# A change to a kernel

A Trainium2 kernel in Tile for eight cores. Each change is traced through the code before it is run; then its result is given, and at the end why.

## The inputs

From the reference program:

~~~python
D_MODEL = 1024
BATCH = 1
SEQ = 512
DEPTH = 1
CTX_LEN = 256
GRID_W = 64
W_R = 1280
H_R = 5
BW = W_R // H_R
LRU_C = 8.0
CONV_R = 4
CONV_R_LEFT = 2
W_G = 1024
H_G = 8
GC = W_G // H_G
CHUNK = 128
D_FF = 2816
N_MOD = 6
EPS = 1e-6
OFF_RX = 0
OFF_RG = OFF_RX + W_R
OFF_U = OFF_RG + W_R
OFF_V = OFF_U + W_G
OFF_GR = OFF_V + W_G
OFF_GG = OFF_GR + D_MODEL
N_IN = OFF_GG + D_MODEL
kernel_name = "hybrid_rglru_gmlp_convffn_diffusion_block"
_first_inputs = setup_float32
_narrow_inputs = setup_float32
~~~

The reference program's inputs, by name, type and shape, before any split over the cores:

~~~text
x: bfloat16 [1, 512, 1024]
c: bfloat16 [1, 1024]
ctx: bfloat16 [1, 256, 1024]
c_ctx: bfloat16 [1024]
w_mod: bfloat16 [1, 1024, 6144]
b_mod: bfloat16 [1, 6144]
g_norm1: bfloat16 [1, 1024]
w_in: bfloat16 [1, 1024, 6656]
conv_w: bfloat16 [1, 4, 1280]
conv_b: bfloat16 [1, 1280]
lru_lam: bfloat16 [1, 2, 1280]
lru_wa: bfloat16 [1, 2, 5, 256, 256]
lru_ba: bfloat16 [1, 2, 1280]
lru_wx: bfloat16 [1, 2, 5, 256, 256]
lru_bx: bfloat16 [1, 2, 1280]
g_v: bfloat16 [1, 1024]
w_s: bfloat16 [1, 8, 128, 128]
b_s: bfloat16 [1, 128, 8]
w_pr: bfloat16 [1, 1280, 1024]
w_pg: bfloat16 [1, 1024, 1024]
w_out: bfloat16 [1, 1024, 1024]
g_norm2: bfloat16 [1, 1024]
w_up: bfloat16 [1, 1024, 5632]
ffn_conv_w: bfloat16 [1, 3, 3, 2816]
ffn_conv_b: bfloat16 [1, 2816]
w_down: bfloat16 [1, 2816, 1024]
g_final: bfloat16 [1024]
~~~

## The kernel

This version passes the check below.

~~~python
from concourse import mybir
import concourse.bass as bass
from concourse.libnrt import PhysicalAddress, get_dma_mask_from_physical, logical_to_physical_core_id
from concourse.masks import make_identity
BF = mybir.dt.bfloat16
F32 = mybir.dt.float32
AF = mybir.ActivationFunctionType
OP = mybir.AluOpType
ET = mybir.EngineType
GROUP = [list(range(8))]
HEAD_SRC = [0, 2, 4, 5, 7]
EPS = 1e-6
NLE = "natural_log_exp_and_others"
UORD = (0, 2, 1, 3)
def input_shard_spec():
    return {}
def kernel(tc, ins, outs):
    nc = tc.nc
    out = outs[0]
    V, S, G, T, SY = nc.vector, nc.scalar, nc.gpsimd, nc.tensor, nc.sync
    def send(dst, src, name, **kw):
        with tc.collective(replica_groups=GROUP, shared_outs=[dst], sems=1) as cc:
            (recv,) = cc.sems
            n = cc.remote_dma_broadcast_einops(dst, src, remote_sem=recv, **kw)
            cc.wait_inc(recv, n, acquire=[dst])
    with (tc.sbuf_pool(name="sb", bufs=1) as sb, tc.psum_pool(name="ps", bufs=1) as ps,
          tc.manual_schedule(engines={ET.SP, ET.Activation, ET.PE, ET.DVE, ET.Pool})):
        def t(shape, dt, name, tag=None):
            return sb.tile(shape, dt, name=name, tag=tag or name)
        def bank(name):
            return ps.tile([128, 512], F32, name=name, tag="one", bufs=3)
        def bankb(name):
            return ps.tile([128, 1024], BF, name=name, tag="aux", bufs=1)
        def aux(name):
            return ps.tile([128, 512], F32, name=name, tag="aux", bufs=1)
        def big(name):
            return ps.tile([128, 1024], F32, name=name, tag="big", bufs=2)
        crow = t([16, 128], BF, "crow")
        rows = t([56, 128], BF, "rows")
        rows2 = t([17, 128], BF, "rows2")
        ident = t([128, 128], BF, "ident")
        r8 = lambda v: v.rearrange("(k p) -> k p", p=128)
        S.dma_start(out=crow[0:8, :], in_=r8(ins["c"][0]))
        S.dma_start(out=crow[8:16, :], in_=r8(ins["c_ctx"]))
        S.dma_start(out=rows[0:48, :], in_=r8(ins["b_mod"][0]))
        S.dma_start(out=rows[48:56, :], in_=r8(ins["g_norm1"][0]))
        S.preload_act_table_set(NLE)
        def index(eng):
            p = eng.snap(eng.partition_id(), min_val=0, max_val=7)
            h = nc.s_assert_within(eng.snap((p * 5) >> 3), 0, 4, skip_runtime_bounds_check_because="core index is below 8")
            return p, h
        pid, head = index(SY)
        make_identity(nc, ident[:])
        pidg, headg = index(G)
        lrow = t([11, 256], BF, "lrow")
        frow = t([10, 352], BF, "frow")
        bsrow = t([1, 128], BF, "bsrow")
        wsq = t([128, 128], BF, "wsq")
        hs_ = bass.ds(headg * 256, 256)
        G.dma_start(out=lrow[0:4, :], in_=ins["conv_w"][0][:, hs_])
        G.dma_start(out=lrow[4:5, :], in_=ins["conv_b"][0:1, hs_])
        G.dma_start(out=lrow[5:7, :], in_=ins["lru_lam"][0][:, hs_])
        G.dma_start(out=lrow[7:9, :], in_=ins["lru_ba"][0][:, hs_])
        G.dma_start(out=lrow[9:11, :], in_=ins["lru_bx"][0][:, hs_])
        wmA = t([128, 8, 256], BF, "wmA", "W4")
        wmB = t([128, 8, 512], BF, "wmB", "W8")
        xc = t([128, 6, 1024], BF, "xc", "X12")
        xo = t([64, 1024], BF, "xo")
        wr = t([128, 8, 1024], BF, "wr", "W16")
        wa = t([128, 2, 2, 256], BF, "wa")
        wx = t([128, 2, 2, 256], BF, "wx")
        wpr = t([128, 10, 1024], BF, "wpr", "W20")
        wpg = t([128, 8, 1024], BF, "wpg", "P16")
        wmod = ins["w_mod"][0].rearrange("(k p) n -> p k n", p=128)
        win = ins["w_in"][0].rearrange("(k p) n -> p k n", p=128)
        for k in range(0, 8, 4):
            SY.dma_start(out=wmA[:, k:k + 4, :], in_=wmod[:, k:k + 4, bass.ds(pid * 256, 256)])
        for i in range(4):
            SY.dma_start(out=xc[:, 2 + i, :], in_=ins["x"][0][i * 128:(i + 1) * 128, :])
        onesb = t([128, 128], BF, "onesb")
        V.memset(onesb[:], 1.0)
        epst = t([128, 1], F32, "epst")
        V.memset(epst[:], EPS)
        eps4 = t([128, 1], F32, "eps4")
        V.memset(eps4[:], 4 * EPS)
        qt = t([128, 1], F32, "qt")
        V.memset(qt[:], 0.25)
        pxp = [t([128, 776], BF, f"pxp{i}") for i in range(2)]
        for i in range(2):
            V.memset(pxp[i][:], 0.0)
        def warm(n, mov):
            p = bank("warm")
            for j in range(n):
                T.matmul(p[:], onesb[:], mov, start=(j == 0), stop=(j == n - 1))
        warm(4, pxp[0][:, 0:512])
        pc = bankb("pc")
        T.transpose(pc[:, 0:16], crow[:], ident[0:16, 0:16])
        e1 = t([128, 16], F32, "e1")
        S.activation(e1[:], pc[:, 0:16], AF.Exp, scale=-1.0)
        V.tensor_scalar(e1[:], e1[:], 1.0, None, OP.add)
        V.reciprocal(e1[:], e1[:])
        sc = t([128, 2, 8], BF, "sc")
        V.tensor_tensor(sc[:].rearrange("p a b -> p (a b)"), pc[:, 0:16], e1[:], OP.mult)
        def modcol(dst, w, blk, ncol):
            for k in range(8):
                T.matmul(dst, w[:, k, blk * 128:(blk + 1) * 128], sc[:, 0:ncol, k], start=(k == 0), stop=(k == 7))
        warm(4, pxp[0][:, 0:512])
        pm = bank("pm")
        for m in range(2):
            modcol(pm[:, 2 * m:2 * m + 2], wmA, m, 2)
        mA = t([128, 4], F32, "mA")
        V.tensor_copy(mA[:], pm[:, 0:4])
        V.tensor_copy(wr[:, 0, 0:1], mA[:, 0:1])
        gA = t([128, 16, 2], F32, "gA")
        send(gA[:].rearrange("p (r j) c -> p r (j c)", j=2), mA[:], "gA", repeat="R p f -> S p R f")
        prow = bankb("prow")
        T.transpose(prow[:, 0:56], rows[:], ident[0:56, 0:56])
        for i in range(2):
            T.transpose(prow[:, 64 + 12 * i:75 + 12 * i], lrow[:, i * 128:(i + 1) * 128], ident[0:11, 0:11])
        cols = t([128, 73], F32, "cols")
        lcol = t([128, 2, 12], F32, "lcol")
        warm(7, pxp[0][:, 0:512])
        G.dma_start(out=rows2[0:8, :], in_=r8(ins["g_norm2"][0]))
        G.dma_start(out=rows2[8:16, :], in_=r8(ins["g_final"]))
        G.dma_start(out=rows2[16:17, :], in_=ins["g_v"][0:1, bass.ds(pidg * 128, 128)])
        G.dma_start(out=frow[0:9, :], in_=ins["ffn_conv_w"][0].rearrange("a b c -> (a b) c")[:, bass.ds(pidg * 352, 352)])
        G.dma_start(out=frow[9:10, :], in_=ins["ffn_conv_b"][0:1, bass.ds(pidg * 352, 352)])
        G.dma_start(out=wsq[:], in_=ins["w_s"][0][bass.ds(pidg, 1)].rearrange("o a b -> (o a) b"))
        G.dma_start(out=bsrow[:], in_=ins["b_s"][0][:, bass.ds(pidg, 1)].rearrange("a o -> o a"), allow_slow_non_contiguous=True)
        gpad = [t([128, 10, 66], BF, f"gpad{i}") for i in range(3)]
        for i in range(3):
            G.memset(gpad[i][:], 0.0)
        for k in range(0, 8, 4):
            SY.dma_start(out=wr[:, k:k + 4, 0:256], in_=win[:, k:k + 4, bass.ds(head * 256, 256)])
        for i in range(2):
            SY.dma_start(out=xc[:, i, :], in_=ins["ctx"][0][i * 128:(i + 1) * 128, :])
        for k in range(0, 8, 4):
            SY.dma_start(out=wr[:, k:k + 4, 512:640], in_=win[:, k:k + 4, bass.ds(pid * 128 + 3584, 128)])
        for d in range(2):
            SY.dma_start(out=wa[:, d], in_=ins["lru_wa"][0][d, bass.ds(head, 1)].rearrange("o (k p) j -> p (o k) j", p=128))
            SY.dma_start(out=wx[:, d], in_=ins["lru_wx"][0][d, bass.ds(head, 1)].rearrange("o (k p) j -> p (o k) j", p=128))
        for k in range(0, 8, 4):
            SY.dma_start(out=wr[:, k:k + 4, 640:768], in_=win[:, k:k + 4, bass.ds(pid * 128 + 2560, 128)])
        SY.dma_start(out=xo[:], in_=ins["x"][0][bass.ds(pid * 64, 64), :])
        for k in range(0, 8, 4):
            SY.dma_start(out=wr[:, k:k + 4, 768:1024], in_=win[:, k:k + 4, bass.ds(pid * 256 + 4608, 256)])
        for k in range(0, 8, 4):
            SY.dma_start(out=wr[:, k:k + 4, 256:512], in_=win[:, k:k + 4, bass.ds(head * 256 + 1280, 256)])
        for k in range(0, 8, 2):
            SY.dma_start(out=wmB[:, k:k + 2, :], in_=wmod[:, k:k + 2, bass.ds(pid * 512 + 2048, 512)])
        for k in range(8):
            SY.dma_start(out=wpg[:, k, :], in_=ins["w_pg"][0][k * 128:(k + 1) * 128, :])
        for k in range(10):
            SY.dma_start(out=wpr[:, k, :], in_=ins["w_pr"][0][k * 128:(k + 1) * 128, :])
        ss = t([128, 6], F32, "ss")
        rs1 = t([128, 6], F32, "rs1")
        xs = t([128, 6, 1024], BF, "xs", "X16")
        def square(i, eng):
            if eng is S:
                S.activation(xs[:, i, :], xc[:, i, :], AF.Square, accum_out=ss[:, i:i + 1])
            else:
                V.scalar_tensor_tensor(xs[:, i, :], xc[:, i, :], 1.0, xc[:, i, :], OP.mult, OP.mult, accum_out=ss[:, i:i + 1])
        def rstd(i):
            s = slice(i, i + 2)
            S.activation(rs1[:, s], ss[:, s], AF.Ln, scale=1.0 / 1024, bias=epst[:])
            S.activation(rs1[:, s], rs1[:, s], AF.Exp, scale=-0.5)
        def scale(i):
            V.tensor_scalar(xs[:, i, :], xc[:, i, :], rs1[:, i:i + 1], None, OP.mult)
        square(2, S)
        square(3, V)
        rstd(2)
        square(4, S)
        V.tensor_copy(cols[:, 0:56], prow[:, 0:56])
        V.tensor_copy(lcol[:, :, 0:11], prow[:, 64:88].rearrange("p (a b) -> p a b", a=2)[:, :, 0:11])
        square(5, V)
        scale(2)
        scale(3)
        rstd(4)
        cdiag = t([128, 8, 128], BF, "cdiag")
        for j in range(4):
            for i in range(2):
                G.tensor_scalar(cdiag[:, 2 * j + i, :], ident[:], lcol[:, i, j:j + 1], None, OP.mult)
        scale(4)
        scale(5)
        hT = t([128, 8, 768], BF, "hT", "W12")
        phx = [ps.tile([128, 2, 512], BF, name=f"phx{j}", tag="big" if j % 2 else "one", bufs=2 if j % 2 else 3) for j in range(4)]
        for i in range(4):
            for k in range(8):
                T.transpose(phx[k // 2][:, k % 2, i * 128:(i + 1) * 128], xs[:, 2 + i, k * 128:(k + 1) * 128], ident[:])
        s1 = t([128, 2, 8], F32, "s1")
        V.tensor_tensor(gA[:], gA[:], cols[:, 0:16].unsqueeze(2).to_broadcast([128, 16, 2]), OP.add)
        for c in range(2):
            V.scalar_tensor_tensor(s1[:, c, :], gA[:, 8:16, c], 1.0, cols[:, 48:56], OP.add, OP.mult)
        def evac_x(k):
            dst, src = hT[:, k, 256:768], phx[k // 2][:, k % 2, :]
            if (k // 2) % 2 == 0:
                S.activation(dst, src, AF.Identity, scale=s1[:, 0, k:k + 1], bias=gA[:, k, 0:1])
            else:
                V.tensor_scalar(dst, src, s1[:, 0, k:k + 1], gA[:, k, 0:1], OP.mult, OP.add)
        square(0, S)
        KO = (0, 2, 1, 3, 4, 6, 5, 7)
        for k in KO:
            evac_x(k)
        square(1, V)
        rstd(0)
        scale(0)
        scale(1)
        prx = [bank(f"prx{i}") for i in range(2)]
        for n, k in enumerate(KO):
            for i in range(2):
                T.matmul(prx[i][:], wr[:, k, i * 128:(i + 1) * 128], hT[:, k, 256:768], start=(n == 0), stop=(n == 7))
        phc = [ps.tile([128, 4, 256], BF, name=f"phc{j}", tag="big", bufs=2) for j in range(2)]
        for i in range(2):
            for k in range(8):
                T.transpose(phc[k // 4][:, k % 4, i * 128:(i + 1) * 128], xs[:, i, k * 128:(k + 1) * 128], ident[:])
        S.copy(pxp[0][:, 261:773], prx[0][:])
        V.tensor_copy(pxp[1][:, 261:773], prx[1][:])
        for k in (0, 4, 1, 5, 2, 6, 3, 7):
            dst, src = hT[:, k, 0:256], phc[k // 4][:, k % 4, :]
            if k < 4:
                S.activation(dst, src, AF.Identity, scale=s1[:, 1, k:k + 1], bias=gA[:, k, 1:2])
            else:
                V.tensor_scalar(dst, src, s1[:, 1, k:k + 1], gA[:, k, 1:2], OP.mult, OP.add)
        xr = [t([128, 1024], BF, f"xr{i}") for i in range(2)]
        pcx = []
        for i in range(2):
            p = bank(f"pcx{i}")
            for j in range(4):
                T.matmul(p[:], cdiag[:, 2 * j + i, :], pxp[i][:, 259 + j:771 + j], start=(j == 0), stop=(j == 3))
            pcx.append(p)
        prc = [big(f"prc{i}") for i in range(2)]
        for i in range(2):
            for k in range(8):
                T.matmul(prc[i][:, 0:256], wr[:, k, i * 128:(i + 1) * 128], hT[:, k, 0:256], start=(k == 0), stop=(k == 7))
        sp = t([128, 2, 2], F32, "sp")
        ab = t([128, 2, 2], F32, "ab")
        S.activation(ab[:], lcol[:, :, 5:7], AF.Abs)
        S.activation(ab[:], ab[:], AF.Exp, scale=-1.0)
        S.activation(ab[:], ab[:], AF.Ln, bias=1.0)
        V.tensor_scalar(sp[:], lcol[:, :, 5:7], -1.0, 0.0, OP.mult, OP.max)
        V.tensor_tensor(sp[:], sp[:], ab[:], OP.add)
        V.tensor_scalar(sp[:], sp[:], -4.0, None, OP.mult)
        hb = t([128, 2, 4], F32, "hb")
        V.tensor_scalar(hb[:], lcol[:, :, 7:11], 0.5, None, OP.mult)
        S.activation(xr[0][:, 256:768], pcx[0][:], AF.Identity, bias=lcol[:, 0, 4:5])
        V.tensor_scalar(xr[1][:, 256:768], pcx[1][:], lcol[:, 1, 4:5], None, OP.add)
        pv = bank("pv")
        def vmm(n):
            for k in range(8):
                T.matmul(pv[:, n * 128:(n + 1) * 128], hT[:, k, 256 + n * 128:384 + n * 128], wr[:, k, 512:640], start=(k == 0), stop=(k == 7))
        S.copy(pxp[0][:, 2:258], prc[0][:, 0:256])
        V.tensor_copy(pxp[1][:, 2:258], prc[1][:, 0:256])
        S.preload_act_table_set("exp_and_others")
        pcc = [big(f"pcc{i}") for i in range(2)]
        for i in range(2):
            for j in range(4):
                T.matmul(pcc[i][:, 0:256], cdiag[:, 2 * j + i, :], pxp[i][:, j:j + 256], start=(j == 0), stop=(j == 3))
        for i in range(2):
            V.tensor_scalar(xr[i][:, 0:256], pcc[i][:, 0:256], lcol[:, i, 4:5], None, OP.add)
        for i in range(2):
            V.tensor_copy(xr[i][:, 768:1024], xr[i][:, 0:256])
        vq = t([128, 512], F32, "vq", "yl")
        vt = t([128, 512], F32, "vt", "rgel")
        vg = t([128, 4, 128], BF, "vg")
        vgf = vg[:].rearrange("p a b -> p (a b)")
        def vgelu1():
            S.activation(vq[:], pv[:], AF.Square, scale=0.044715 ** 0.5)
            V.scalar_tensor_tensor(vt[:], vq[:], 1.0, pv[:], OP.add, OP.mult)
        def vgelu2():
            V.scalar_tensor_tensor(vgf, vt[:], 1.0, pv[:], OP.add, OP.mult)
            vsq = t([128, 4, 128], BF, "vsq", "sq")
            V.tensor_tensor(vsq[:], vg[:], vg[:], OP.mult)
            V.tensor_reduce(vss[:], vsq[:], mybir.AxisListType.X, OP.add)
            send(vssg[:], vss[:], "vss", repeat="R p f -> S p R f")
        vss = t([128, 4], F32, "vss")
        vssg = t([128, 8, 4], F32, "vssg")
        aall = t([128, 4, 768], F32, "aall", "A12")
        gi, a2, a2p = {}, {}, {}
        fcol = t([128, 3, 10], F32, "fcol")
        fdiag = t([128, 13, 128], BF, "fdiag")
        gfd = t([128, 8, 128], BF, "gfd")
        def xmm(p, o):
            for k in range(8):
                T.matmul(p, wr[:, k, o:o + 128], hT[:, k, 256:768], start=(k == 0), stop=(k == 7))
        mt = {}
        def gates_pe(u):
            d, i = u // 2, u % 2
            pp = {}
            for nm, w in (("r", wa), ("i", wx)):
                pp[nm] = p = big("pg" + nm)
                for (o, a, n) in (((512, 256, 512),) if d == 0 else ((0, 256, 512),)):
                    for k in range(2):
                        T.matmul(p[:, o:o + n], w[:, d, k, i * 128:(i + 1) * 128], xr[k][:, a:a + n], start=(k == 0), stop=(k == 1))
            for nm, w in (("r", wa), ("i", wx)):
                for (o, a, n) in (((256, 0, 256),) if d == 0 else ((512, 768, 256),)):
                    for k in range(2):
                        T.matmul(pp[nm][:, o:o + n], w[:, d, k, i * 128:(i + 1) * 128], xr[k][:, a:a + n], start=(k == 0), stop=(k == 1))
            return pp
        def gates(u, pp):
            d, i = u // 2, u % 2
            full = lambda p: p[:, 256:1024] if d == 0 else p[:, 0:768]
            S.activation(aall[:, u, :], full(pp["r"]), AF.Tanh, scale=0.5, bias=hb[:, i, d:d + 1])
            gi[u] = t([128, 768], BF, f"gi{u}")
            S.activation(gi[u][:], full(pp["i"]), AF.Tanh, scale=0.5, bias=hb[:, i, 2 + d:3 + d])
            x0 = 0 if d == 0 else 256
            V.scalar_tensor_tensor(gi[u][:], gi[u][:], 1.0, xr[i][:, x0:x0 + 768], OP.add, OP.mult)
            S.activation(aall[:, u, :], aall[:, u, :], AF.Exp, scale=sp[:, i, d:d + 1], bias=sp[:, i, d:d + 1])
            if d == 0:
                a2p[i] = t([128, 2, 768], F32, f"a2p{i}", "a2p")
            a2[u] = a2p[i][:, d, :]
            if u == 1:
                vgelu2()
            V.tensor_tensor(a2[u], aall[:, u, :], aall[:, u, :], OP.mult)
        def root(u):
            mt[u] = t([128, 768], BF, f"m{u}", f"m{UORD.index(u)}")
            S.activation(mt[u][:], a2[u], AF.Sqrt, scale=-0.25, bias=qt[:])
        def scan(u):
            V.tensor_tensor(gi[u][:], gi[u][:], mt[u][:], OP.mult)
            hs[u] = t([128, 768], BF, f"hs{u}")
            if u < 2:
                V.tensor_tensor_scan(hs[u][:], aall[:, u, :], gi[u][:], 0.0, OP.mult, OP.add)
            else:
                V.tensor_tensor_scan(hs[u][:, ::-1], aall[:, u, ::-1], gi[u][:, ::-1], 0.0, OP.mult, OP.add)
        def y_r(i, E):
            E.tensor_tensor(yl[:, i, :], hs[i][:, 256:768], hs[2 + i][:, 0:512], OP.add)
            E.tensor_tensor(sB[:, :, i, :], yl[:, i, :].rearrange("p (s f) -> p s f", s=8), rgel[:, i, :].rearrange("p (s f) -> p s f", s=8), OP.mult)
        hs = {}
        sA = t([128, 8, 3, 64], BF, "sA")
        sB = t([128, 8, 2, 64], BF, "sB")
        ug = t([128, 512], BF, "ug")
        yg = t([128, 4, 128], BF, "yg")
        s2 = t([128, 8], F32, "s2")
        m2h = t([128, 8], F32, "m2h")
        vr = t([128, 4], F32, "vr")
        pp0 = gates_pe(0)
        pf = bankb("pf")
        for i in range(3):
            n = 128 if i < 2 else 96
            T.transpose(pf[0:n, i * 10:i * 10 + 10], frow[:, i * 128:i * 128 + n], ident[0:10, 0:10])
        T.transpose(pf[:, 128:256], wsq[:], ident[:])
        T.transpose(pf[:, 256:273], rows2[:], ident[0:17, 0:17])
        for k in range(8):
            T.transpose(pf[:, 512 + k * 64:576 + k * 64], xo[:, k * 128:(k + 1) * 128], ident[0:64, 0:64])
        for i in range(3):
            n = 128 if i < 2 else 96
            V.tensor_copy(fcol[0:n, i, :], pf[0:n, i * 10:i * 10 + 10])
        V.tensor_copy(cols[:, 56:73], pf[:, 256:273])
        wsT = t([128, 128], BF, "wsT")
        V.tensor_copy(wsT[:], pf[:, 128:256])
        x1 = t([128, 8, 64], F32, "x1")
        V.tensor_copy(x1[:].rearrange("p a b -> p (a b)"), pf[:, 512:1024])
        gates(0, pp0)
        gates(2, gates_pe(2))
        for n in range(4):
            vmm(n)
        vgelu1()
        S.preload_act_table(AF.Sqrt)
        root(0)
        root(2)
        S.preload_act_table_set("exp_and_others")
        pu = bank("pu")
        xmm(pu[:], 640)
        pp1 = gates_pe(1)
        S.activation(vt[:], vt[:], AF.Tanh, scale=0.7978845608028654)
        scan(0)
        scan(2)
        gates(1, pp1)
        pgt = [bank(f"pgate{j}") for j in range(2)]
        xmm(pgt[0][:], 768)
        pp3 = gates_pe(3)
        pm2 = aux("pm2")
        for m in range(4):
            modcol(pm2[:, m:m + 1], wmB, m, 1)
        T.matmul(pm2[:, 128:256], onesb[0:1, :], bsrow[:], start=True, stop=True)
        xmm(pgt[1][:], 896)
        mB = t([128, 4], F32, "mB")
        V.tensor_copy(mB[:], pm2[:, 0:4])
        bsb = t([128, 128], BF, "bsb")
        V.tensor_copy(bsb[:], pm2[:, 128:256])
        gB = t([128, 32], F32, "gB")
        send(gB[:].rearrange("p (r j) -> p r j", j=4), mB[:], "gB", repeat="R p f -> S p R f")
        gates(3, pp3)
        prg = [big(f"prg{i}") for i in range(2)]
        for i in range(2):
            xmm(prg[i][:, 0:512], 256 + 128 * i)
        S.preload_act_table(AF.Sqrt)
        root(1)
        root(3)
        V.tensor_reduce(vr[:], vssg[:].rearrange("p r f -> p f r"), mybir.AxisListType.X, OP.add)
        S.activation(vr[:], vr[:], AF.Sqrt, scale=1.0 / 1024, bias=eps4[:])
        scan(1)
        V.reciprocal(vr[:], vr[:])
        S.preload_act_table(AF.Gelu_apprx_tanh)
        rgel = t([128, 2, 512], BF, "rgel2", "rgel")
        yl = t([128, 2, 512], BF, "yl2", "yl")
        S.activation(ug[:], pu[:], AF.Gelu_apprx_tanh)
        for i in range(2):
            S.activation(rgel[:, i, :], prg[i][:, 0:512], AF.Gelu_apprx_tanh)
        for n in range(4):
            S.activation(vg[:, n, :], vg[:, n, :], AF.Identity, scale=vr[:, n:n + 1])
        psx = aux("psx")
        for n in range(4):
            T.matmul(psx[:, n * 128:(n + 1) * 128], vg[:, n, :], wsT[:], start=True, stop=True)
        warm(8, hT[:, 0, 0:512])
        for j in range(2):
            S.activation(sA[:, :, j, :], pgt[j][:].rearrange("p (s f) -> p s f", s=8), AF.Tanh, scale=0.5)
        S.activation(yg[:].rearrange("p a b -> p (a b)"), psx[:], AF.Identity, scale=cols[:, 72:73])
        S.preload_act_table_set(NLE)
        y_r(0, G)
        scan(3)
        y_r(1, V)
        rB = t([128, 8, 2, 64], BF, "rB", "xr0")
        rA = t([128, 8, 3, 64], BF, "rA", "W4")
        V.tensor_tensor(yg[:], yg[:], bsb[:].unsqueeze(1).to_broadcast([128, 4, 128]), OP.add)
        V.tensor_tensor(sA[:, :, 2, :], yg[:].rearrange("p a (s f) -> p (a s) f", f=64), ug[:].rearrange("p (s f) -> p s f", s=8), OP.mult)
        with tc.collective(replica_groups=GROUP, shared_outs=[rB[:], rA[:]], sems=2) as cc:
            n0 = cc.remote_dma_broadcast_einops(rB[:], sB[:], remote_sem=cc.sems[0], rearrange="R p S a f -> S p R a f")
            n1 = cc.remote_dma_broadcast_einops(rA[:], sA[:], remote_sem=cc.sems[1], rearrange="R p S a f -> S p R a f")
            cc.wait_inc(cc.sems[0], n0, acquire=[rB[:]])
            cc.wait_inc(cc.sems[1], n1, acquire=[rA[:]])
        V.tensor_tensor(gB[:], gB[:], cols[:, 16:48], OP.add)
        V.scalar_tensor_tensor(s2[:], gB[:, 16:24], 1.0, cols[:, 56:64], OP.add, OP.mult)
        V.tensor_scalar(m2h[:], gB[:, 0:8], 0.5, None, OP.mult)
        for j in range(8):
            G.tensor_scalar(gfd[:, j, :], ident[:], cols[:, 64 + j:65 + j], None, OP.mult)
        for j in range(9):
            G.tensor_scalar(fdiag[:, j, :], ident[:], fcol[:, 0, j:j + 1], None, OP.mult)
        for j in range(4):
            G.tensor_scalar(fdiag[0:96, 9 + j, 0:96], ident[0:96, 0:96], fcol[0:96, 2, j:j + 1], None, OP.mult)
        wout = t([128, 8, 1024], BF, "wout", "X16")
        wup = t([128, 8, 2, 352], BF, "wup", "X12")
        for k in range(8):
            SY.dma_start(out=wout[:, k, :], in_=ins["w_out"][0][k * 128:(k + 1) * 128, :])
        wu = ins["w_up"][0].rearrange("(k p) (g n) -> p k g n", p=128, g=2)
        for k in range(0, 8, 2):
            for g in range(2):
                SY.dma_start(out=wup[:, k:k + 2, g, :], in_=wu[:, k:k + 2, g, bass.ds(pid * 352, 352)])
        wd0 = t([128, 8, 1024], BF, "wd0", "W16")
        wd1 = t([128, 6, 1024], BF, "wd1", "W12")
        wd2 = t([128, 6, 1024], BF, "wd2", "A12")
        wd3 = t([128, 4, 1024], BF, "wd3", "W8")
        wdt = {}
        for r in range(8):
            wdt[0, r] = wd0[:, r, :]
            wdt[1, r] = wd1[:, r, :] if r < 6 else wd3[:, r - 6, :]
            wdt[2, r] = wd2[:, r, :] if r < 6 else wd3[:, r - 4, :]
        def loaddown(i):
            n = 128 if i < 2 else 96
            for r in range(8):
                SY.dma_start(out=wdt[i, r][0:n, :], in_=ins["w_down"][0][r * 352 + i * 128:r * 352 + i * 128 + n, :])
        def hold(w, src):
            V.tensor_copy(w[0:96, :, 0:1], src.unsqueeze(1).to_broadcast([96, w.shape[1], 1]))
        b3 = lambda p: p[:].rearrange("p (a b) -> p a b", a=8)
        hold(wd0, rB[0:96, 0, 0, 0:1])
        loaddown(0)
        mg = t([128, 8, 64], F32, "mg")
        g4 = lambda a: a.rearrange("p (r j) f -> p r j f", j=2)
        mr = t([128, 8, 64], F32, "mr", "cdiag")
        mm = t([128, 8, 64], BF, "mm")
        ppr = bank("ppr")
        for b in range(8):
            for k in range(10):
                T.matmul(ppr[:, b * 64:(b + 1) * 64], wpr[:, k, b * 128:(b + 1) * 128], rB[:, HEAD_SRC[k // 2], k % 2, :], start=(k == 0), stop=(k == 9))
        V.scalar_tensor_tensor(g4(mr[:]), rA[:, 0:4, 0:2, :], 1.0, g4(b3(ppr)), OP.add, OP.mult)
        for h in range(2):
            ppg = bank("ppg")
            for b in range(4):
                bb = 4 * h + b
                for r in range(8):
                    T.matmul(ppg[:, b * 64:(b + 1) * 64], wpg[:, r, bb * 128:(bb + 1) * 128], rA[:, r, 2, :], start=(r == 0), stop=(r == 7))
            hh = slice(4 * h, 4 * h + 4)
            V.scalar_tensor_tensor(g4(mg[:, hh, :]), rA[:, 4 + 2 * h:6 + 2 * h, 0:2, :], 1.0, ppg[:, 0:256].rearrange("p (r j f) -> p r j f", r=2, j=2), OP.add, OP.mult)
            V.tensor_tensor(mm[:, hh, :], mg[:, hh, :], mr[:, hh, :], OP.add)
        sq = t([128, 8, 64], BF, "sq2", "sq")
        pss = aux("pss")
        for h in range(2):
            po = big("po")
            for b in range(4):
                bb = 4 * h + b
                for k in range(8):
                    T.matmul(po[:, b * 64:(b + 1) * 64], wout[:, k, bb * 128:(bb + 1) * 128], mm[:, k, :], start=(k == 0), stop=(k == 7))
            for b in range(4):
                bb = 4 * h + b
                V.scalar_tensor_tensor(x1[:, bb, :], po[:, b * 64:(b + 1) * 64], m2h[:, bb:bb + 1], x1[:, bb, :], OP.mult, OP.add)
            S.activation(sq[:, 4 * h:4 * h + 4, :], x1[:, 4 * h:4 * h + 4, :], AF.Square)
        for k in range(8):
            T.matmul(pss[:, 0:64], onesb[:], sq[:, k, :], start=(k == 0), stop=(k == 7))
        r2 = t([128, 64], F32, "r2")
        S.activation(r2[:], pss[:, 0:64], AF.Ln, scale=1.0 / 1024, bias=epst[:])
        S.activation(r2[:], r2[:], AF.Exp, scale=-0.5)
        h2o = t([128, 8, 64], BF, "h2o")
        h2 = [t([128, 8, 4, 64], BF, f"h2{h}", "W20" if h == 0 else "h2b") for h in range(2)]
        for h in range(2):
            hh = slice(4 * h, 4 * h + 4)
            V.tensor_tensor(mg[:, hh, :], x1[:, hh, :], r2[:].unsqueeze(1).to_broadcast([128, 4, 64]), OP.mult)
            for k in range(4 * h, 4 * h + 4):
                if k % 4 >= 2:
                    S.activation(h2o[:, k, :], mg[:, k, :], AF.Identity, scale=s2[:, k:k + 1], bias=gB[:, 8 + k:9 + k])
                else:
                    V.tensor_scalar(h2o[:, k, :], mg[:, k, :], s2[:, k:k + 1], gB[:, 8 + k:9 + k], OP.mult, OP.add)
        S.preload_act_table(AF.Gelu_apprx_tanh)
        with tc.collective(replica_groups=GROUP, shared_outs=[h2[0][:], h2[1][:]], sems=2) as cc:
            ns = []
            for h in range(2):
                ns.append(cc.remote_dma_broadcast_einops(h2[h][:].rearrange("p r k f -> p r (k f)"), h2o[:, 4 * h:4 * h + 4, :].rearrange("p k f -> p (k f)"),
                                                         remote_sem=cc.sems[h], repeat="R p f -> S p R f"))
            for h in range(2):
                cc.wait_inc(cc.sems[h], ns[h], acquire=[h2[h][:]])
        ya = t([64, 2, 8, 512], BF, "ya", "P16")
        G.memset(ya[:], 0.0)
        warm(10, h2o[:].rearrange("p a b -> p (a b)"))
        for w in (wd1, wd2, wd3):
            hold(w, h2[1][0:96, 0, 0, 0:1])
        loaddown(1)
        loaddown(2)
        N3 = (128, 128, 96)
        pfg = [bank(f"pfg{i}") for i in range(3)]
        def upmm(p, g, i, ks):
            n = N3[i]
            for k in ks:
                T.matmul(p[0:n, :], wup[:, k, g, i * 128:i * 128 + n], h2[k // 4][:, :, k % 4, :], start=(k == 0), stop=(k == 7))
        for i in (1, 2, 0):
            upmm(pfg[i], 0, i, range(4))
        for i in (1, 2, 0):
            upmm(pfg[i], 0, i, range(4, 8))
            n = N3[i]
            S.copy(gpad[i][0:n, 1:9, 1:65], pfg[i][0:n, :].rearrange("p (a b) -> p a b", a=8))
        rC = [t([128, 8, 64], BF, f"rC{i}") for i in range(3)]
        z = None
        def gel(i, src):
            n = N3[i]
            gl = t([128, 512], BF, f"gl{i}", f"m{i}")
            S.activation(gl[0:n, :], src, AF.Gelu_apprx_tanh, bias=fcol[0:n, i, 9:10])
            return gl
        def convpe(i):
            n = N3[i]
            p = big("pfc")
            for j in range(9):
                a, b = j // 3, j % 3
                T.matmul(p[0:n, 0:512], fdiag[0:n, j, 0:n], gpad[i][0:n, a:a + 8, b:b + 64], start=(j == 0), stop=(j == 8))
            return gel(i, p[0:n, 0:512])
        def convpart():
            p = big("pfc2")
            for j in range(4):
                a, b = j // 3, j % 3
                T.matmul(p[0:96, 0:512], fdiag[0:96, 9 + j, 0:96], gpad[2][0:96, a:a + 8, b:b + 64], start=(j == 0), stop=(j == 3))
            return p
        acc = [None] + [t([128, 8, 64], F32, f"acc{i}", f"gi{i}") for i in (1, 2)]
        def taps(i, js):
            n = N3[i]
            for j in js:
                a, b = j // 3, j % 3
                src = gpad[i][0:n, a:a + 8, b:b + 64]
                if i == 2 and j == 4:
                    V.scalar_tensor_tensor(acc[i][0:n], src, fcol[0:n, i, j:j + 1], part[0:n, 0:512].rearrange("p (a b) -> p a b", a=8), OP.mult, OP.add)
                elif j == 0:
                    V.tensor_scalar(acc[i][0:n], src, fcol[0:n, i, j:j + 1], None, OP.mult)
                else:
                    V.scalar_tensor_tensor(acc[i][0:n], src, fcol[0:n, i, j:j + 1], acc[i][0:n], OP.mult, OP.add)
        def gelacc(i):
            return gel(i, acc[i][0:N3[i]].rearrange("p a b -> p (a b)"))
        def up(i):
            p = bank("pfu")
            upmm(p, 1, i, range(8))
            return p
        def combine(i, gl, pu_):
            n = N3[i]
            a = t([128, 8, 64], BF, f"act{i}")
            V.tensor_tensor(a[0:n].rearrange("p s f -> p (s f)"), pu_[0:n, :], gl[0:n, :], OP.mult)
            return a
        with tc.collective(replica_groups=GROUP, shared_outs=[rC[i][0:N3[i]] for i in range(3)], sems=3) as cc:
            def exchange(i, gl, pu_):
                n = N3[i]
                a = combine(i, gl, pu_)
                m = cc.remote_dma_broadcast_einops(rC[i][0:n], a[0:n], remote_sem=cc.sems[i], rearrange="R p S f -> S p R f")
                cc.wait_inc(cc.sems[i], m, acquire=[rC[i][0:n]])
            taps(1, range(9))
            g0 = convpe(0)
            part = convpart()
            g1 = gelacc(1)
            u0 = up(0)
            exchange(0, g0, u0)
            u1 = up(1)
            taps(2, range(4, 7))
            exchange(1, g1, u1)
            taps(2, range(7, 9))
            g2 = gelacc(2)
            u2 = up(2)
            exchange(2, g2, u2)
        S.preload_act_table_set(NLE)
        z = aux("z")
        for i in range(3):
            n = N3[i]
            for b in range(8):
                for r in range(8):
                    T.matmul(z[:, b * 64:(b + 1) * 64], wdt[i, r][0:n, b * 128:(b + 1) * 128], rC[i][0:n, r, :],
                             start=(i == 0 and b == 0 and r == 0), stop=(i == 2 and b == 7 and r == 7))
        x2 = t([128, 512], BF, "x2")
        sq2 = t([128, 512], BF, "sq3", "sq")
        pt = [big(f"pt{h}") for h in range(2)]
        m5b = lambda h: gB[:, 24 + 4 * h:28 + 4 * h].unsqueeze(2).to_broadcast([128, 4, 64])
        zt = t([128, 8, 64], F32, "zt", "mg")
        for k in range(4, 8):
            S.activation(zt[:, k, :], z[:, k * 64:(k + 1) * 64], AF.Identity, scale=gB[:, 24 + k:25 + k])
        V.tensor_tensor(zt[:, 0:4, :], z[:, 0:256].rearrange("p (a b) -> p a b", a=4), m5b(0), OP.mult)
        for h in range(2):
            hh = slice(4 * h, 4 * h + 4)
            V.tensor_tensor(x2[:, 256 * h:256 * h + 256].rearrange("p (a b) -> p a b", a=4), zt[:, hh, :], x1[:, hh, :], OP.add)
            S.activation(sq2[:, 256 * h:256 * h + 256], x2[:, 256 * h:256 * h + 256], AF.Square)
        ps3 = aux("ps3")
        for k in range(8):
            T.matmul(ps3[0:64, 0:1], sq2[:, k * 64:(k + 1) * 64], onesb[:, 0:1], start=(k == 0), stop=(k == 7))
        for k in range(8):
            T.matmul(pt[k // 4][0:64, k % 4 * 128:k % 4 * 128 + 128], x2[:, k * 64:(k + 1) * 64], gfd[:, k, :], start=True, stop=True)
        r3 = t([64, 1], F32, "r3")
        S.activation(r3[:], ps3[0:64, 0:1], AF.Ln, scale=1.0 / 1024, bias=epst[0:64, :])
        S.activation(r3[:], r3[:], AF.Exp, scale=-0.5)
        yo = t([64, 1024], BF, "yo", "yl")
        ov = out[0].rearrange("(r t) (h d) -> t h r d", t=64, h=2)
        S.activation(yo[:, 0:512], pt[0][0:64, 0:512], AF.Identity, scale=r3[:])
        V.tensor_scalar(yo[:, 512:1024], pt[1][0:64, 0:512], r3[:], None, OP.mult)
        with tc.collective(replica_groups=GROUP, shared_outs=[ya[:]], sems=2) as cc:
            for arm in tc.SwitchCoreId([ET.Pool]):
                rank = arm.logical % 8
                me = arm.pa.phys
                phys = [logical_to_physical_core_id(arm.logical - rank + r, arm.node_id_4) for r in range(8)]
                to = PhysicalAddress.from_phys(phys[0], node_id=arm.node_id_4)
                if rank:
                    for h in range(2):
                        cc.remote_dma(ya[:, h, rank, :], yo[:, h * 512:(h + 1) * 512], remote_sem=cc.sems[h],
                                      pid=to.pnc, routing_id=to.rid, dma_engine_mask=get_dma_mask_from_physical(me, phys[0]))
                else:
                    cc.wait_entry_barrier(synchronizes=[ya[:]])
                    n = sum(get_dma_mask_from_physical(p, phys[0]).bit_count() for p in phys[1:])
                    for h in range(2):
                        cc.wait_inc(cc.sems[h], n, acquire=[ya[:, h]])
        for h in range(2):
            S.dma_start(out=ov[:, h, 0, :], in_=yo[:, h * 512:(h + 1) * 512])
        for h in range(2):
            SY.dma_start(out=ov[:, h, 1:8, :], in_=ya[:, h, 1:8, :])
~~~

## The check

Each version is built for the chip and then run in the instruction-level simulator with its race detector on. The run must end, and the outputs must be finite and agree with the reference within bounds. A version can fail by a data race, a semaphore race, a deadlock, NaN or inf, wrong values, a read of memory that it has not written, or a refusal by the build. The simulator fills memory that was never written with NaN and refuses most reads of bytes that still belong to an earlier tile. Tile gives a tile its slot at its first write; tiles of one tag take their slots in the order in which the code first writes them, while other ready work may be reordered; a deadlock over slots is found when the kernel is built.

## Change 1, to the kernel above

~~~diff
--- before.py
+++ after.py
@@ -277,7 +277,7 @@
         aall = t([128, 4, 768], F32, "aall", "A12")
         gi, a2, a2p = {}, {}, {}
         fcol = t([128, 3, 10], F32, "fcol")
-        fdiag = t([128, 13, 128], BF, "fdiag")
+        fdiag = t([128, 17, 128], BF, "fdiag")
         gfd = t([128, 8, 128], BF, "gfd")
         def xmm(p, o):
             for k in range(8):
@@ -379,6 +379,9 @@
         V.tensor_copy(bsb[:], pm2[:, 128:256])
         gB = t([128, 32], F32, "gB")
         send(gB[:].rearrange("p (r j) -> p r j", j=4), mB[:], "gB", repeat="R p f -> S p R f")
+        G.tensor_tensor(gB[:], gB[:], cols[:, 16:48], OP.add)
+        shb = t([128, 8], BF, "shb")
+        G.tensor_copy(shb[:], gB[:, 8:16])
         gates(3, pp3)
         prg = [big(f"prg{i}") for i in range(2)]
         for i in range(2):
@@ -398,10 +401,23 @@
             S.activation(rgel[:, i, :], prg[i][:, 0:512], AF.Gelu_apprx_tanh)
         for n in range(4):
             S.activation(vg[:, n, :], vg[:, n, :], AF.Identity, scale=vr[:, n:n + 1])
+        warm(6, hT[:, 0, 0:512])
         psx = aux("psx")
         for n in range(4):
             T.matmul(psx[:, n * 128:(n + 1) * 128], vg[:, n, :], wsT[:], start=True, stop=True)
-        warm(8, hT[:, 0, 0:512])
+        wout = t([128, 8, 1024], BF, "wout", "X16")
+        wup = t([128, 8, 2, 352], BF, "wup", "X12")
+        for k in range(8):
+            SY.dma_start(out=wout[:, k, :], in_=ins["w_out"][0][k * 128:(k + 1) * 128, :])
+        wu = ins["w_up"][0].rearrange("(k p) (g n) -> p k g n", p=128, g=2)
+        for k in range(0, 8, 2):
+            for g in range(2):
+                SY.dma_start(out=wup[:, k:k + 2, g, :], in_=wu[:, k:k + 2, g, bass.ds(pid * 352, 352)])
+        wshr = t([1, 2, 352], BF, "wshr")
+        pws = big("pws")
+        for g in range(2):
+            for k in range(8):
+                T.matmul(pws[0:1, g * 512:g * 512 + 352], shb[:, k:k + 1], wup[:, k, g, :], start=(k == 0), stop=(k == 7))
         for j in range(2):
             S.activation(sA[:, :, j, :], pgt[j][:].rearrange("p (s f) -> p s f", s=8), AF.Tanh, scale=0.5)
         S.activation(yg[:].rearrange("p a b -> p (a b)"), psx[:], AF.Identity, scale=cols[:, 72:73])
@@ -418,23 +434,17 @@
             n1 = cc.remote_dma_broadcast_einops(rA[:], sA[:], remote_sem=cc.sems[1], rearrange="R p S a f -> S p R a f")
             cc.wait_inc(cc.sems[0], n0, acquire=[rB[:]])
             cc.wait_inc(cc.sems[1], n1, acquire=[rA[:]])
-        V.tensor_tensor(gB[:], gB[:], cols[:, 16:48], OP.add)
         V.scalar_tensor_tensor(s2[:], gB[:, 16:24], 1.0, cols[:, 56:64], OP.add, OP.mult)
         V.tensor_scalar(m2h[:], gB[:, 0:8], 0.5, None, OP.mult)
+        S.copy(wshr[:], pws[0:1, :].rearrange("p (g f) -> p g f", g=2)[:, :, 0:352])
         for j in range(8):
-            G.tensor_scalar(gfd[:, j, :], ident[:], cols[:, 64 + j:65 + j], None, OP.mult)
+            S.activation(gfd[:, j, :], ident[:], AF.Identity, scale=cols[:, 64 + j:65 + j])
+        for j in range(4):
+            G.tensor_scalar(fdiag[:, 9 + j, :], ident[:], fcol[:, 1, j:j + 1], None, OP.mult)
         for j in range(9):
             G.tensor_scalar(fdiag[:, j, :], ident[:], fcol[:, 0, j:j + 1], None, OP.mult)
         for j in range(4):
-            G.tensor_scalar(fdiag[0:96, 9 + j, 0:96], ident[0:96, 0:96], fcol[0:96, 2, j:j + 1], None, OP.mult)
-        wout = t([128, 8, 1024], BF, "wout", "X16")
-        wup = t([128, 8, 2, 352], BF, "wup", "X12")
-        for k in range(8):
-            SY.dma_start(out=wout[:, k, :], in_=ins["w_out"][0][k * 128:(k + 1) * 128, :])
-        wu = ins["w_up"][0].rearrange("(k p) (g n) -> p k g n", p=128, g=2)
-        for k in range(0, 8, 2):
-            for g in range(2):
-                SY.dma_start(out=wup[:, k:k + 2, g, :], in_=wu[:, k:k + 2, g, bass.ds(pid * 352, 352)])
+            S.activation(fdiag[0:96, 13 + j, 0:96], ident[0:96, 0:96], AF.Identity, scale=fcol[0:96, 2, j:j + 1])
         wd0 = t([128, 8, 1024], BF, "wd0", "W16")
         wd1 = t([128, 6, 1024], BF, "wd1", "W12")
         wd2 = t([128, 6, 1024], BF, "wd2", "A12")
@@ -473,44 +483,43 @@
             V.tensor_tensor(mm[:, hh, :], mg[:, hh, :], mr[:, hh, :], OP.add)
         sq = t([128, 8, 64], BF, "sq2", "sq")
         pss = aux("pss")
-        for h in range(2):
-            po = big("po")
-            for b in range(4):
-                bb = 4 * h + b
-                for k in range(8):
-                    T.matmul(po[:, b * 64:(b + 1) * 64], wout[:, k, bb * 128:(bb + 1) * 128], mm[:, k, :], start=(k == 0), stop=(k == 7))
-            for b in range(4):
-                bb = 4 * h + b
-                V.scalar_tensor_tensor(x1[:, bb, :], po[:, b * 64:(b + 1) * 64], m2h[:, bb:bb + 1], x1[:, bb, :], OP.mult, OP.add)
-            S.activation(sq[:, 4 * h:4 * h + 4, :], x1[:, 4 * h:4 * h + 4, :], AF.Square)
-        for k in range(8):
-            T.matmul(pss[:, 0:64], onesb[:], sq[:, k, :], start=(k == 0), stop=(k == 7))
-        r2 = t([128, 64], F32, "r2")
-        S.activation(r2[:], pss[:, 0:64], AF.Ln, scale=1.0 / 1024, bias=epst[:])
-        S.activation(r2[:], r2[:], AF.Exp, scale=-0.5)
         h2o = t([128, 8, 64], BF, "h2o")
         h2 = [t([128, 8, 4, 64], BF, f"h2{h}", "W20" if h == 0 else "h2b") for h in range(2)]
-        for h in range(2):
-            hh = slice(4 * h, 4 * h + 4)
-            V.tensor_tensor(mg[:, hh, :], x1[:, hh, :], r2[:].unsqueeze(1).to_broadcast([128, 4, 64]), OP.mult)
-            for k in range(4 * h, 4 * h + 4):
-                if k % 4 >= 2:
-                    S.activation(h2o[:, k, :], mg[:, k, :], AF.Identity, scale=s2[:, k:k + 1], bias=gB[:, 8 + k:9 + k])
-                else:
-                    V.tensor_scalar(h2o[:, k, :], mg[:, k, :], s2[:, k:k + 1], gB[:, 8 + k:9 + k], OP.mult, OP.add)
-        S.preload_act_table(AF.Gelu_apprx_tanh)
-        with tc.collective(replica_groups=GROUP, shared_outs=[h2[0][:], h2[1][:]], sems=2) as cc:
+        Lo = t([128, 64], F32, "Lo")
+        Lr = t([128, 8, 64], F32, "Lr")
+        with tc.collective(replica_groups=GROUP, shared_outs=[h2[0][:], h2[1][:], Lr[:]], sems=3) as cc:
             ns = []
             for h in range(2):
-                ns.append(cc.remote_dma_broadcast_einops(h2[h][:].rearrange("p r k f -> p r (k f)"), h2o[:, 4 * h:4 * h + 4, :].rearrange("p k f -> p (k f)"),
+                po = big("po")
+                hh = slice(4 * h, 4 * h + 4)
+                for b in range(4):
+                    bb = 4 * h + b
+                    for k in range(8):
+                        T.matmul(po[:, b * 64:(b + 1) * 64], wout[:, k, bb * 128:(bb + 1) * 128], mm[:, k, :], start=(k == 0), stop=(k == 7))
+                for b in range(4):
+                    bb = 4 * h + b
+                    V.scalar_tensor_tensor(x1[:, bb, :], po[:, b * 64:(b + 1) * 64], m2h[:, bb:bb + 1], x1[:, bb, :], OP.mult, OP.add)
+                S.activation(sq[:, hh, :], x1[:, hh, :], AF.Square)
+                V.tensor_tensor(h2o[:, hh, :], x1[:, hh, :], s2[:, hh].unsqueeze(2).to_broadcast([128, 4, 64]), OP.mult)
+                ns.append(cc.remote_dma_broadcast_einops(h2[h][:].rearrange("p r k f -> p r (k f)"), h2o[:, hh, :].rearrange("p k f -> p (k f)"),
                                                          remote_sem=cc.sems[h], repeat="R p f -> S p R f"))
-            for h in range(2):
-                cc.wait_inc(cc.sems[h], ns[h], acquire=[h2[h][:]])
+            for k in range(8):
+                T.matmul(pss[:, 0:64], onesb[:], sq[:, k, :], start=(k == 0), stop=(k == 7))
+            S.activation(Lo[:], pss[:, 0:64], AF.Ln, scale=1.0 / 1024, bias=epst[:])
+            ns.append(cc.remote_dma_broadcast_einops(Lr[:], Lo[:], remote_sem=cc.sems[2], repeat="R p f -> S p R f"))
+            for h in range(3):
+                cc.wait_inc(cc.sems[h], ns[h], acquire=[(h2[0], h2[1], Lr)[h][:]])
         ya = t([64, 2, 8, 512], BF, "ya", "P16")
         G.memset(ya[:], 0.0)
-        warm(10, h2o[:].rearrange("p a b -> p (a b)"))
+        warm(5, mm[:].rearrange("p a b -> p (a b)"))
+        std = t([1, 512], BF, "std")
+        r2b = t([128, 512], F32, "r2b")
+        lrf = Lr[:].rearrange("p a b -> p (a b)")
+        S.activation(std[:], lrf[0:1, :], AF.Exp, scale=0.5)
+        S.activation(r2b[:], lrf, AF.Exp, scale=-0.5)
+        S.preload_act_table(AF.Gelu_apprx_tanh)
         for w in (wd1, wd2, wd3):
-            hold(w, h2[1][0:96, 0, 0, 0:1])
+            hold(w, Lr[0:96, 0, 0:1])
         loaddown(1)
         loaddown(2)
         N3 = (128, 128, 96)
@@ -518,73 +527,76 @@
         def upmm(p, g, i, ks):
             n = N3[i]
             for k in ks:
-                T.matmul(p[0:n, :], wup[:, k, g, i * 128:i * 128 + n], h2[k // 4][:, :, k % 4, :], start=(k == 0), stop=(k == 7))
-        for i in (1, 2, 0):
-            upmm(pfg[i], 0, i, range(4))
-        for i in (1, 2, 0):
-            upmm(pfg[i], 0, i, range(4, 8))
-            n = N3[i]
-            S.copy(gpad[i][0:n, 1:9, 1:65], pfg[i][0:n, :].rearrange("p (a b) -> p a b", a=8))
+                T.matmul(p[0:n, :], wup[:, k, g, i * 128:i * 128 + n], h2[k // 4][:, :, k % 4, :], start=(k == 0), stop=False)
+        def upend(p, g, i):
+            n = N3[i]
+            T.matmul(p[0:n, :], wshr[0:1, g, i * 128:i * 128 + n], std[:], start=False, stop=True)
+        v3 = lambda a: a.rearrange("p (a b) -> p a b", a=8)
+        def gate_in(i):
+            n = N3[i]
+            V.tensor_tensor(gpad[i][0:n, 1:9, 1:65], v3(pfg[i][0:n, :]), v3(r2b[0:n, :]), OP.mult)
         rC = [t([128, 8, 64], BF, f"rC{i}") for i in range(3)]
-        z = None
         def gel(i, src):
             n = N3[i]
             gl = t([128, 512], BF, f"gl{i}", f"m{i}")
             S.activation(gl[0:n, :], src, AF.Gelu_apprx_tanh, bias=fcol[0:n, i, 9:10])
             return gl
-        def convpe(i):
-            n = N3[i]
-            p = big("pfc")
-            for j in range(9):
+        def conv(i, d, nt):
+            n = N3[i]
+            p = big(f"pfc{i}")
+            for j in range(nt):
                 a, b = j // 3, j % 3
-                T.matmul(p[0:n, 0:512], fdiag[0:n, j, 0:n], gpad[i][0:n, a:a + 8, b:b + 64], start=(j == 0), stop=(j == 8))
-            return gel(i, p[0:n, 0:512])
-        def convpart():
-            p = big("pfc2")
-            for j in range(4):
-                a, b = j // 3, j % 3
-                T.matmul(p[0:96, 0:512], fdiag[0:96, 9 + j, 0:96], gpad[2][0:96, a:a + 8, b:b + 64], start=(j == 0), stop=(j == 3))
+                T.matmul(p[0:n, 0:512], fdiag[0:n, d + j, 0:n], gpad[i][0:n, a:a + 8, b:b + 64], start=(j == 0), stop=(j == nt - 1))
             return p
         acc = [None] + [t([128, 8, 64], F32, f"acc{i}", f"gi{i}") for i in (1, 2)]
-        def taps(i, js):
+        def taps(i, js, p):
             n = N3[i]
             for j in js:
                 a, b = j // 3, j % 3
-                src = gpad[i][0:n, a:a + 8, b:b + 64]
-                if i == 2 and j == 4:
-                    V.scalar_tensor_tensor(acc[i][0:n], src, fcol[0:n, i, j:j + 1], part[0:n, 0:512].rearrange("p (a b) -> p a b", a=8), OP.mult, OP.add)
-                elif j == 0:
-                    V.tensor_scalar(acc[i][0:n], src, fcol[0:n, i, j:j + 1], None, OP.mult)
-                else:
-                    V.scalar_tensor_tensor(acc[i][0:n], src, fcol[0:n, i, j:j + 1], acc[i][0:n], OP.mult, OP.add)
+                V.scalar_tensor_tensor(acc[i][0:n], gpad[i][0:n, a:a + 8, b:b + 64], fcol[0:n, i, j:j + 1], v3(p[0:n, 0:512]) if j == 4 else acc[i][0:n], OP.mult, OP.add)
         def gelacc(i):
             return gel(i, acc[i][0:N3[i]].rearrange("p a b -> p (a b)"))
         def up(i):
             p = bank("pfu")
             upmm(p, 1, i, range(8))
+            upend(p, 1, i)
             return p
-        def combine(i, gl, pu_):
-            n = N3[i]
-            a = t([128, 8, 64], BF, f"act{i}")
-            V.tensor_tensor(a[0:n].rearrange("p s f -> p (s f)"), pu_[0:n, :], gl[0:n, :], OP.mult)
-            return a
+        def norm(i, gl):
+            n = N3[i]
+            V.tensor_tensor(gl[0:n, :], gl[0:n, :], r2b[0:n, :], OP.mult)
+        for i in (1, 0, 2):
+            upmm(pfg[i], 0, i, range(4))
+        for i in (1, 0):
+            upmm(pfg[i], 0, i, range(4, 8))
+            upend(pfg[i], 0, i)
+            gate_in(i)
+        p1 = conv(1, 9, 4)
+        upmm(pfg[2], 0, 2, range(4, 8))
+        upend(pfg[2], 0, 2)
+        taps(1, range(4, 5), p1)
+        gate_in(2)
         with tc.collective(replica_groups=GROUP, shared_outs=[rC[i][0:N3[i]] for i in range(3)], sems=3) as cc:
             def exchange(i, gl, pu_):
                 n = N3[i]
-                a = combine(i, gl, pu_)
+                a = t([128, 8, 64], BF, f"act{i}")
+                V.tensor_tensor(a[0:n].rearrange("p s f -> p (s f)"), pu_[0:n, :], gl[0:n, :], OP.mult)
                 m = cc.remote_dma_broadcast_einops(rC[i][0:n], a[0:n], remote_sem=cc.sems[i], rearrange="R p S f -> S p R f")
                 cc.wait_inc(cc.sems[i], m, acquire=[rC[i][0:n]])
-            taps(1, range(9))
-            g0 = convpe(0)
-            part = convpart()
+            p0 = conv(0, 0, 9)
+            g0 = gel(0, p0[0:128, 0:512])
+            taps(1, range(5, 9), p1)
             g1 = gelacc(1)
+            norm(0, g0)
             u0 = up(0)
+            p2 = conv(2, 13, 4)
+            taps(2, range(4, 6), p2)
             exchange(0, g0, u0)
             u1 = up(1)
-            taps(2, range(4, 7))
+            norm(1, g1)
+            taps(2, range(6, 9), p2)
+            g2 = gelacc(2)
             exchange(1, g1, u1)
-            taps(2, range(7, 9))
-            g2 = gelacc(2)
+            norm(2, g2)
             u2 = up(2)
             exchange(2, g2, u2)
         S.preload_act_table_set(NLE)
~~~

### Trace

1. Hunks in order.
   - `fdiag` grows from 13 to 17 blocks.
   - `gB`'s bias add moves to Pool, right after its `send`, and a new `shb` copy follows.
   - `warm(6)` (tag "one") goes before `psx`. The `wout` and `wup` loads (X16, X12) move up. New: `wshr` and `pws` (tag "big").
   - `wshr` is copied out of `pws`. `gfd` and fdiag 13..16 are built on ScalarE, fdiag 9..12 on Pool.
   - The h2 collective gets a third semaphore and new tiles `Lo`, `Lr`. The sends happen inside the `po` loop, and `r2` goes.
   - New `std` and `r2b`; `hold` reads `Lr`. The up-projection gets `upend`; `gate_in`, `conv`, `taps` and `norm` are rewritten.

2. Is the algebra kept? Before, h2 = x1·r·s2 + shift. Now `h2o` holds x1·s2, and `upend` adds `wshr` × `std`. `std` = exp(0.5·Ln(v)) = 1/r, and `r2b` = exp(-0.5·Ln(v)) = r. `gate_in` multiplies by `r2b`, giving r·(x1·s2)W + shift·W. The value half gets r through `norm` on `gl`. `shb` takes `gB[:, 8:16]` after `cols[:, 16:48]` is added, the slice the old bias `gB[:, 8 + k:9 + k]` used. The bf16 roundings of `shb`, `wshr` and `std` are of the size already present in `h2o`.

3. Column order: the h2 operand `[:, :, k % 4, :]` is (r, f), 8·64 = 512. `Lr` is [128, 8, 64], flattened to (r, f), the same. `pss` is a ones matmul, so every partition holds the sum, and partition 0 serves `std`.

4. Pool add of `gB`: could it run before the receipt or hang? `send` ends with `cc.wait_inc(recv, n, acquire=[dst])`, and the add reads that dst. Each core sends before it waits, and `mB` needs only work that precedes the add. `cols` was written by VectorE earlier. The removed VectorE add leaves `s2` and `m2h` as readers after Pool's write. Operands are all SBUF, legal for Pool.

5. Early weight loads. X16 was `xs`, last read by the `phc` transposes; X12 was `xc`, last read by `scale(1)`. Both come far earlier. `pws` reads `wup` after its DMA and `shb` after Pool; nothing they wait on depends on `pws`.

6. Tag "big", two slots of two banks. `prg0` and `prg1` hold both until the two `rgel` activations, which precede on ScalarE. `pws` takes one; group g starts at column g·512, so 352 columns stay in one bank each. `S.copy(wshr…)` reads columns 0:352 and 512:864, all written. Then two `po`, then `pfc1`, `pfc0`, `pfc2`. The third needs `p1` released: its only reader is tap j=4, as `taps(1, range(5, 9), p1)` reads `acc`. That tap precedes on VectorE, so the slot comes free.

7. Tag "one", three slots: `pu`, `pgate0`, `pgate1`, then `warm`. `warm` waits for the `ug` activation, issued earlier and not dependent on `psx`. `pgate` readers come later on ScalarE, but `warm` does not need those slots. Later `warm(5)`, `pfg1`, `pfg0`, `pfg2`, then three `pfu`: each `pfg` is released by its `gate_in`, before the `up` that could need it.

8. Is there a cycle between PE and VectorE? PE: conv(1) waits `gate_in(1)`; then `upmm(pfg[2])`; then `p0`, `u0`, `p2`. VectorE: `gate_in(1)`, `gate_in(0)`, tap 4 of group 1 (after conv(1)), `gate_in(2)`, taps 5..8, `norm(0)` (after ScalarE's g0), then taps 4,5 of group 2 (after `p2`). Every wait points at an earlier written instruction; no cycle.

9. Taps run by hand. Group 0: fdiag 0..8. Group 1: PE j=0..3 with fdiag 9..12 from `fcol[:, 1, j]`, VectorE j=4..8. Group 2: fdiag 13..16, VectorE 4,5 then 6,7,8. `acc` is first written at j=4 from PSUM, so no unwritten read; that instruction has one PSUM tensor input, within VectorE's limit of one per the Trainium skill.

10. Accumulation flags: `upmm` starts at k==0 and never stops; `upend` uses start=False, stop=True. The split group `pfg2` stays open while other matmuls use other banks, so its written-bits are not cleared.

11. Collective: `h2[0]` on W20 follows `wpr`, last read by `ppr` before the block; `shared_outs` names all three tiles. `Lr` is first read after `cc.wait_inc` on semaphore 2. `hold` on `wd1` (W12) follows `hT`, last read by `warm(6)`. `Ln` and both `Exp` run under NLE, before the Gelu preload.

12. Space, in bytes per partition, rounded to 32.
    - Large shared tags: W4 4096, W8 8192, X12 12288, W16 16384, W20 20480, P16 16384, X16 16384, W12 12288, A12 12288; 118784.
    - The rest before the change comes to about 86496: gi 7168, m 6144, hs 6144, a2p 6144, h2b 4096, xr 4096, wa and wx 4096, gpad 4032, fdiag 3328, pxp 3136, rC and act 6144, sA and sB 5120, and the small tiles. Total 205280.
    - Added: fdiag 1024, wshr 1408, Lr 2048, std 1024, r2b 2048, shb 32; Lo replaces r2 at 256. Net 7584, total 212864.
    - 208 KiB is 212992, which leaves 128 bytes. The Trainium skill calls the usable size about 208 KiB, 224 less 16 of descriptor scratch. The sum fits, but any unseen constant tile would use that margin.

13. Weighing: dataflow, slots and orders close. The riskiest new access is the read of `Lr` by `std` and `r2b`, closed by `cc.wait_inc(cc.sems[h], ns[h], acquire=[(h2[0], h2[1], Lr)[h][:]])`. The remaining doubt is the 128-byte margin, where a build refusal would come first. The printed lines show a fit, so a pass is the forecast.

Verdict before the run: it passes the check (chance of passing: 70 in 100).

### Result

The version was refused by the build.

~~~text
ValueError: Not enough space for pool "sb" with 207.875 kb per partition, max_allocated=0 in MemoryType.SB. There was 207.8740234375 kb per partition left
Pool allocated at kernel.py:33
~~~

## Trying a fix

The message gives pool "sb" 207.875 kb per partition, which is 212864 bytes, and says 207.8740234375 kb were left, which is 212863 bytes. The pool is one byte too large. Step 12 counts the same 212864 but sets it against a nominal 212992. The change adds 7584 bytes: `fdiag` 1024, `wshr` 1408, `Lr` 2048, `std` 1024, `r2b` 2048, `shb` 32. A repair must give one new tile bytes already held by a dead one. `r2b` is local, and its 2048 bytes equal the "cdiag" slot. That slot's last tile, `mr`, is last read when `mm` is formed, on which `Lr` and so `r2b` depend. `Lr` is a remote target and is better left in its own place.

~~~diff
--- before.py
+++ after.py
@@ -514,5 +514,5 @@
         warm(5, mm[:].rearrange("p a b -> p (a b)"))
         std = t([1, 512], BF, "std")
-        r2b = t([128, 512], F32, "r2b")
+        r2b = t([128, 512], F32, "r2b", "cdiag")
         lrf = Lr[:].rearrange("p a b -> p (a b)")
         S.activation(std[:], lrf[0:1, :], AF.Exp, scale=0.5)
~~~

The pool falls by 2048 bytes to 210816, which leaves 2047 bytes below the reported limit. The order on the tag becomes `cdiag`, `mr`, `r2b`, and the added wait is for VectorE's reads of `mr`, all written before the `po` matmuls, so no cycle arises. The remaining risk is a second fault that the build refusal hid, in the new collective, the PSUM slots or the values; the traced orders show none. Chance of passing: 82 in 100.

The patched version passed the check.

The run confirms that the build accepts the pool and that no second fault appears; the patched version was not run on a chip. It does not confirm the sum 210816, only that the pool fits. The patch cures the fault for the check and gives up no part of the change: `r2b` already followed `mm`, so the wait for `mr` takes no overlap. `Lo` could likewise share `crow`, 256 bytes each; no run tested that. The try's "must" is too strong: the pool was one byte over, so any other saving in a slot would serve too.

## Why change 1 failed

The rule is in the code: `t(...)` uses `tag or name`, so a tile without a tag of its own choosing gets a slot named after it, and the pool holds the sum of all slots whether or not their tiles are alive at the same time. The limit comes from the message. Before the change the sum was 205280 by the trace's count, which left 7583 bytes, and that room protected these lines.

On a chip. The build refuses this version, so no program exists and nothing reaches a chip.

The trace in hindsight. Step 12 went wrong, not in its sum but in its limit: "208 KiB is 212992, which leaves 128 bytes". The Trainium skill's SBUF page gives about 208 KiB, a rounded figure, and the step treated it as exact to the byte. The build had 129 bytes less. The message does not say what takes them; fixed storage outside the pool is likely.

The firm fact available beforehand was that the earlier kernel fits. A sum that lands 128 bytes under an approximate limit could not support "The printed lines show a fit". Five of the six new names added slots, while `Lo` took over the bytes of `r2`. The tag "cdiag", whose last tile `mr` is dead once `mm` is formed, was there for one of them.

Step 13 did name the margin as the remaining doubt, with a build refusal as its form, but still forecast a pass. Step 7 also goes from `warm` to `warm(5)` without listing `ppr` and the two `ppg` tiles of tag "one"; that omission does not bear on this result.

To carry over. When a change adds tiles with tags of their own and the byte sum ends within a few hundred bytes of an approximate SBUF limit, the sum does not show a fit. Compare it with the total known to build, and check whether the new tiles could share slots whose tiles are dead.
